# A change to a kernel

A Trainium2 kernel in Tile. Each change is traced through the code before it is run; then its result is given, and at the end why.

## The inputs

From the reference program:

~~~python
D_MODEL = 1024
BATCH = 1
SEQ = 256
DEPTH = 2
D_MIX = 2 * D_MODEL
SSD_WIDTH = D_MIX // 2
SSD_HEAD_DIM = 64
SSD_HEADS = SSD_WIDTH // SSD_HEAD_DIM
SSD_GROUPS = 2
SSD_STATE = 64
SSD_CONV = 4
SSD_CHUNK = 128
D_XBC = SSD_WIDTH + 2 * SSD_GROUPS * SSD_STATE
D_SSD_IN = SSD_WIDTH + D_XBC + SSD_HEADS
MLSTM_WIDTH = D_MIX // 4
MLSTM_HEAD_DIM = 128
MLSTM_HEADS = MLSTM_WIDTH // MLSTM_HEAD_DIM
MLSTM_CONV = 4
MLSTM_CHUNK = 128
D_MLSTM_IN = 2 * MLSTM_WIDTH + 2 * MLSTM_HEADS
RWKV_WIDTH = D_MIX // 4
RWKV_HEAD_DIM = 64
RWKV_HEADS = RWKV_WIDTH // RWKV_HEAD_DIM
RWKV_DECAY_RANK = 64
RWKV_AAA_RANK = 64
RWKV_GATE_RANK = 128
D_RWKV_IN = 3 * RWKV_WIDTH + RWKV_DECAY_RANK + RWKV_AAA_RANK + RWKV_GATE_RANK
D_IN = D_SSD_IN + D_MLSTM_IN + D_RWKV_IN
D_FF = 2816
FFN_HALF = 0.5
EPS = 1e-6
RWKV_GN_EPS = 64e-5
_first_inputs = first_inputs
_narrow_inputs = first_inputs
CTX_LEN = 256
GRID_W = 64
N_MIXERS = 2
FFN_DIM = 2816
N_FOURIER_GROUPS = 4
RET_HEADS = 4
N_MOD = 9
def setup_inputs(seed=0):
    out = dict(first_inputs(seed))
    for name, value in second_inputs(seed + 1).items():
        if name != "x":
            out[name + "_2"] = value
    return out
def setup_inputs(seed=0):
    import zlib
    import numpy as np
    out = dict(_drawn_inputs(seed))
    spreads = {}
    factors = {'ctx_2': 7.327,
     'c_ctx_2': 6.366,
     'ada_b_2': 8.0,
     'norm_g_2': 8.0,
     'final_g_2': 7.871,
     'four_b_2': 64.0,
     'ret_decay_2': 7.111}
    for name, (base, spread) in spreads.items():
        noise = np.random.default_rng([zlib.crc32(name.encode()), seed]).standard_normal(out[name].shape)
        drawn = base * np.exp(spread * noise) if base else spread * noise
        out[name] = jnp.asarray(drawn.astype(out[name].dtype))
    for name, factor in factors.items():
        out[name] = (out[name] * factor).astype(out[name].dtype)
    return out
~~~

## The kernel

This version passes the check below. Parts that the changes do not touch are left out, as marked.

~~~python
from contextlib import ExitStack, nullcontext
import numpy as np
import concourse.bass as bass
import concourse.tile as tile
from concourse import mybir
from concourse._compat import with_exitstack
F32 = mybir.dt.float32
F32R = mybir.dt.float32r
AF = mybir.ActivationFunctionType
ALU = mybir.AluOpType
PSUM = bass.MemoryType.PSUM
D = 1024
T = 256
NL = 2
FF = 2816
NF = FF // 128
EPS = 1e-6
GN_EPS = 64e-5
GROUPS = 4
RH = 4
def _cols_spec():
    s = []
# ... lines 23 to 39 left out
COL = {}
# ... lines 41 to 44 left out
NCOL = _n
Z0, XBC0, DT0, XM0, O0, IF0, RW0 = 0, 1024, 2304, 2320, 2832, 3344, 3352
WIN_TILES = [XBC0 + 128 * i for i in range(10)]
WIN_TILES += [Z0 + 128 * i for i in range(8)]
RW_ORDER = [12, 13]
# ... lines 50 to 53 left out
def _dft():
    n = np.arange(256)
    ang = 2.0 * np.pi * ((n[:, None] * n[None, :]) % 256) / 256.0
    return (np.cos(ang) / 16.0).astype(np.float32), (np.sin(ang) / 16.0).astype(np.float32)
# ... lines 58 to 77 left out
CONST_ORDER = ["ident", "blk", "ones", "neg", "tri", "m4", "lev", "i64"]
CONST_W = {"ident": 128, "blk": 128, "ones": 128, "neg": 128, "tri": 128, "m4": 128, "lev": 384, "i64": 64}
CONST_N = sum(CONST_W.values())
def _consts2():
    C, S = _dft()
# ... lines 83 to 91 left out
    col = np.tile(np.arange(64, dtype=np.float32), 4)
# ... lines 93 to 99 left out
class Stream:
    def __init__(self, nc, plan, praw, phi, bufs, raw_bufs):
        self.nc, self.plan, self.praw, self.phi = nc, plan, praw, phi
        self.bufs, self.raw_bufs = bufs, raw_bufs
        self.n_dma = self.n_split = self.n_get = 0
        self.raw, self.hl = {}, {}
        self.pool_every = 0
    def _dma(self):
        i = self.n_dma
        ap, n = self.plan[i]
        t = self.praw.tile([128, 1024], F32, name="wr", tag="wr", bufs=self.raw_bufs)
        self.nc.sync.dma_start(out=t[:, 0:n], in_=ap)
        self.raw[i] = t
        self.n_dma += 1
    def _split(self):
        i = self.n_split
        n = self.plan[i][1]
        t = self.raw.pop(i)
        hi = self.phi.tile([128, 1024], F32R, name="wh", tag="wh", bufs=self.bufs)
        lo = self.phi.tile([128, 1024], F32R, name="wl", tag="wl", bufs=self.bufs)
        self.nc.scalar.copy(out=hi[:, 0:n], in_=t[:, 0:n])
        eng = self.nc.gpsimd if self.pool_every and i % self.pool_every == 0 else self.nc.vector
        eng.tensor_sub(out=lo[:, 0:n], in0=t[:, 0:n], in1=hi[:, 0:n].bitcast(F32))
        self.hl[i] = (hi, lo)
        self.n_split += 1
    def ahead(self):
        lim = len(self.plan)
        while self.n_split < min(self.n_get + self.bufs, lim):
            while self.n_dma < min(self.n_split + self.raw_bufs, lim):
                self._dma()
            self._split()
        while self.n_dma < min(self.n_split + self.raw_bufs, lim):
            self._dma()
    def get(self, held=0):
        self.n_get -= held
        self.ahead()
        self.n_get += held
        r = self.hl.pop(self.n_get)
        self.n_get += 1
        return r
def drive(main, *sides, ratio=1):
    sides = [s for s in sides if s is not None]
    for _ in main:
        for _ in range(ratio):
            for s in list(sides):
                if next(s, sides) is sides:
                    sides.remove(s)
    while sides:
        for s in list(sides):
            if next(s, sides) is sides:
                sides.remove(s)
def run(gen):
    for _ in gen:
        pass
def chain(*gens):
    for g in gens:
        yield from g
class Kernel:
    def __init__(self, tc, a, out, dbg=None):
        self.tc, self.nc, self.a, self.out = tc, tc.nc, a, out
        self.dbg = dbg or (lambda *x: None)
        self.n_ada = 0
        self.n_first = 1000
        self.nf_up, self.nf_dn = 2, 2
        self.n_ssd, self.n_rw, self.n_ml = 0, 0, 0
    def mm(self, out, lhsT, rhs, start=True, stop=True):
        self.nc.tensor.matmul(out=out, lhsT=lhsT, rhs=rhs, start=start, stop=stop)
    def mm3(self, out, wh, wl, xh, xl, start, stop):
        self.mm(out, wh, xh, start, False)
        self.mm(out, wh, xl, False, False)
        self.mm(out, wl, xh, False, stop)
    def act(self, out, in_, func, **k):
        self.nc.scalar.activation(out=out, in_=in_, func=func, **k)
    def stt(self, out, in0, scalar, in1, op0, op1):
        return self.nc.vector.scalar_tensor_tensor(out, in0, scalar, in1, op0=op0, op1=op1)
    def tt(self, out, in0, in1, op, eng=None):
        return (eng or self.nc.vector).tensor_tensor(out, in0, in1, op=op)
    def ts(self, out, in0, s1, s2, op0, op1=None):
        k = {} if op1 is None else {"op1": op1}
        self.nc.vector.tensor_scalar(out, in0, s1, s2, op0=op0, **k)
    def split(self, full, hi, lo):
        self.nc.scalar.copy(out=hi, in_=full)
        self.tt(lo, full, hi.bitcast(F32), ALU.subtract)
    def col(self, name, i=0, n=1):
        o, w = COL[name]
        return self.cols[:, o + i:o + i + n]
    def cst(self, name):
        o = 0
        for k in CONST_ORDER:
            if k == name:
                return self.consts[:, o:o + CONST_W[k]]
            o += CONST_W[k]
    def sb(self, pool, shape, tag, bufs=1, dtype=F32):
        return pool.tile(shape, dtype, name=tag, tag=tag, bufs=bufs)
    def acc(self):
        return self.p_acc.tile([128, 512], F32, name="acc", tag="acc", bufs=self.n_acc)
    def misc(self):
        return self.p_acc.tile([128, 512], F32, name="m", tag="m", bufs=self.n_m)
    def rsqrt(self, out, v, n):
        self.tt(out, v, self.mhalf[:, 0:n], ALU.pow, eng=self.nc.gpsimd)
    def first(self):
        return self.tc.high_priority(offset=self.n_first)
    def norm_begin(self):
        return {"acc": self.sb(self.p_tmp, [128, T], "nacc", 3)}
    def norm_add(self, st, k, x, scale=1.0):
        if k == 0:
            self.act(st["acc"], x, AF.Square, scale=scale)
        else:
            q = self.sb(self.p_tmp, [128, T], "nsq", 2)
            self.act(q, x, AF.Square, scale=scale)
            if k < 7:
                self.tt(st["acc"], st["acc"], q, ALU.add)
            else:
                st["last"] = q
    def norm_rstd(self, st):
        ps = self.misc() if self.n_pn == 0 else self.p_acc.tile([128, 512], F32, name="pn", tag="pn", bufs=self.n_pn)
        ones = self.cst("ones")
        for t in range(2):
            c = slice(128 * t, 128 * t + 128)
            self.mm(ps[:, t:t + 1], st["acc"][:, c], ones[:, 0:1], True, False)
            self.mm(ps[:, t:t + 1], st["last"][:, c], ones[:, 0:1], False, True)
        v = self.sb(self.p_tmp, [128, 2], "nv", 2)
        r = self.sb(self.p_tmp, [128, 2], "nr", 2)
        with self.first():
            self.ts(v, ps[:, 0:2], 1.0 / D, EPS, ALU.mult, ALU.add)
            self.rsqrt(r, v, 2)
        yield
        for t in range(2):
            self.mm(ps[:, 256 + 128 * t:384 + 128 * t], r[:, t:t + 1].to_broadcast([128, 128]),
                    self.cst("ident"))
        st["rb"] = ps[:, 256:512]
        yield
    def norm_apply(self, st, xs, gain, shift, xh, xl):
        with self.first():
            for k in range(8):
                f = self.sb(self.p_nf, [128, T], "nf", 2)
                self.stt(f, xs[k], gain[:, k:k + 1], st["rb"], ALU.mult, ALU.mult)
                self.act(xh[k], f, AF.Identity, bias=shift[:, k:k + 1])
                self.stt(xl[k], f, shift[:, k:k + 1], xh[k].bitcast(F32), ALU.add, ALU.subtract)
    def by_k(self, ps, us, xh, xl, ks=range(8)):
        for k in ks:
            c = slice(128 * k, 128 * k + 128)
            for p, (wh, wl) in zip(ps, us):
                self.mm3(p, wh[:, c], wl[:, c], xh[k], xl[k], k == 0, k == 7)
    def ffn_post(self, f, gate, up, hh, hl, n, rb=None):
# ... lines 245 to 256 left out
    def hT(self, i):
        if i not in self.h_t:
            self.h_t[i] = (self.sb(self.p_ph, [128, 512], f"hh{i}", 1, F32R),
                           self.sb(self.p_ph, [128, 512], f"hl{i}", 1, F32R))
        return self.h_t[i]
    def ffn_256(self, xh, xl, resid, rb=None):
        W = self.W
# ... lines 264 to 291 left out
    def ada(self):
        nc = self.nc
        ident = self.cst("ident")
        raw = {}
        plan = [(l, g, k) for l in range(NL) for g in range(9) for k in range(8)]
        def load(i):
            if i < len(plan):
                l, g, k = plan[i]
                t = self.sb(self.p_ada, [128, 1024], "adaw", 2)
                nc.sync.dma_start(out=t, in_=self.a["ada"][l, g, k])
                raw[i] = t
        load(0)
        ps = None
        for i, (l, g, k) in enumerate(plan):
            load(i + 1)
            w = raw.pop(i)
            if k == 0:
                ps = self.p_acc.tile([128, 512], F32, name="pa", tag="pa", bufs=self.n_pa)
# ... lines 310 to 343 left out
    def fill(self, n, after=None):
        with self.tc.issue_after(after.ins) if after else nullcontext():
            for _ in range(n):
                if self.n_ada < self.ada_end:
                    next(self.ada_lane, None)
    def conv(self, l, i, ps, rb, pad, dst):
        nc = self.nc
        nc.gpsimd.memset(pad[:, 0:3], 0.0)
        self.tt(pad[:, 3:259], ps, rb, ALU.mult)
        ps = pad[:, 3:259]
        y = self.sb(self.p_a, [128, T], "cvy", 2)
        th = self.sb(self.p_a, [128, T], "cvt", 2)
        self.act(y, ps, AF.Identity, scale=self.col(f"conv{l}", 4 * i + 3), bias=self.col(f"convb{l}", i))
        for k in range(3):
            self.stt(y, pad[:, k:k + T], self.col(f"conv{l}", 4 * i + k), y, ALU.mult, ALU.add)
        self.act(th, y, AF.Tanh)
        self.stt(dst, th, 1.0, y, ALU.add, ALU.mult)
    def shift(self, l, i, ps, rb, dst):
        pad = self.sb(self.p_a, [128, 260], "pad", 2)
        self.nc.gpsimd.memset(pad[:, 0:1], 0.0)
        us = self.sb(self.p_a, [128, T], "cvy", 2)
        self.tt(us, ps, rb, ALU.mult)
        self.act(pad[:, 1:257], us, AF.Copy, scale=self.col(f"mu{l}", i))
        f = (lambda x: x) if len(dst.shape) == 2 else (lambda x: x.rearrange("p (c t) -> p c t", t=64))
        self.stt(dst, f(us), self.omm[l][:, i:i + 1], f(pad[:, 0:256]), ALU.mult, ALU.add)
    def rows(self, l, ps, rb, S):
        with self.tc.tile_pool(name=f"rows{l}", bufs=1, reuse_waits="tile") as P:
            yield from self.rows_(l, ps, rb, S, P)
        S["rows"] = True
    def rows_(self, l, ps, rb, S, P):
        nc, PA = self.nc, self.p_a
        ident, tri = self.cst("ident"), self.cst("tri")
        row = lambda tag: self.sb(P, [128, T], tag)
        R = S["R"] = {}
        x, li = row("rw0"), row("rw1")
        n, h16, h4 = slice(0, 68), slice(0, 16), slice(0, 4)
        self.tt(x[n], ps[n], rb[n], ALU.mult)
        self.act(li[h4], x[32:36], AF.Identity, bias=self.col(f"bias{l}")[32:36])
        self.ts(x[n], x[n], self.col(f"bias{l}")[n], self.col("sgn")[n], ALU.add, ALU.mult)
        yield
        yield
        pt = self.misc()
        for c in range(2):
            nc.tensor.transpose(pt[:, 68 * c:68 * c + 68], x[n, 128 * c:128 * c + 128], ident[n, n])
        xt = self.sb(P, [128, 2, 24], "xt")
        pv = pt[:, 0:136].rearrange("p (c n) -> p c n", c=2)
# ... lines 390 to 392 left out
        v = xt[:, :, 0:20]
        e = self.sb(PA, [128, 2, 20], "sp0")
        s, z, q = (small(f"sp{i}") for i in range(1, 4))
        self.stt(s, v, -1.0, v, ALU.mult, ALU.max)
        self.act(e, s, AF.Exp, scale=-1.0)
# ... lines 398 to 405 left out
        self.ts(s, v, 0.0, None, ALU.max)
        sp = e
        self.stt(sp, q, 2.0, s, ALU.mult, ALU.add)
        al = z
        self.tt(al[:, :, 0:16], sp[:, :, 0:16], self.aneg[l].unsqueeze(1).to_broadcast([128, 2, 16]), ALU.mult)
        self.ts(al[:, :, 16:20], sp[:, :, 16:20], -1.0, None, ALU.mult)
        yield
        pr, pf = self.misc(), self.misc()
        for c in range(2):
            cc = slice(128 * c, 128 * c + 128)
            self.mm(pr[h16, cc], al[:, c, 0:16], tri)
            self.mm(pf[h4, cc], al[:, c, 16:20], tri)
        for c in range(2):
            self.mm(pf[:, 256 + 20 * c:276 + 20 * c], tri, al[:, c, :])
        self.mm(pf[:, 296:312], self.cst("ones"), al[:, 0, 0:16])
        ecr = self.sb(PA, [128, 128], "ecr")
        self.act(ecr[h16], pr[h16, 128:256], AF.Exp)
        ach = self.sb(PA, [128, T], "rw6", 1, F32R)
        acl = self.sb(PA, [128, T], "rw7", 1, F32R)
        self.split(pr[h16, 0:256], ach[h16], acl[h16])
        pc = pf[:, 256:296].rearrange("p (c n) -> p c n", c=2)
        na = self.sb(PA, [128, 2, 16], "na")
        self.ts(na, pc[:, :, 0:16], -1.0, None, ALU.mult)
        de = self.sb(PA, [128, 16], "de")
        self.tt(de, pf[:, 296:312], na[:, 0, :], ALU.add)
        self.act(de, de, AF.Exp)
        gc = self.sb(self.p_ph, [128, 2, 4], "gcol")
        self.tt(gc, xt[:, :, 20:24], pc[:, :, 16:20], ALU.subtract)
        R.update(ach=ach, acl=acl, ecr=ecr, na=na, dt=sp, de=de, gc=gc)
        g = li
        self.tt(g[h4], li[h4], pf[h4, 0:256], ALU.subtract)
        bc, mx = row("rw2"), row("rw3")
        nc.scalar.copy(out=bc[h4], in_=pf[h4, 0:256])
        mp = self.sb(P, [128, 1], "mp")
        nc.vector.tensor_tensor_scan(mx[h4, 0:128], g[h4, 0:128], g[h4, 0:128], 0.0, op0=ALU.max, op1=ALU.max)
        self.tt(mp[h4], bc[h4, 127:128], mx[h4, 127:128], ALU.add)
        nc.vector.tensor_tensor_scan(mx[h4, 128:256], g[h4, 128:256], g[h4, 128:256], mp[h4], op0=ALU.max, op1=ALU.max)
        R4 = self.sb(self.p_ph, [128, 640], "r4")
        self.ts(R4[h4, 0:256], mx[h4], -1.0, None, ALU.mult)
        self.tt(bc[h4], bc[h4], mx[h4], ALU.add)
        self.act(R4[h4, 256:512], bc[h4], AF.Exp, scale=-1.0)
        self.act(R4[h4, 512:640], mx[h4, 128:256], AF.Exp, scale=-1.0, bias=mp[h4])
        R["R4"] = R4
        yield
    def win(self, l, xh, xl, rb, S):
        P, PA = self.p_ph, self.p_a
        W = self.W
        S["xs"] = self.sb(P, [128, 8, T], "xs")
        S["sz"] = self.sb(PA, [128, 8, T], "sz")
        S["xm"] = self.sb(P, [128, 4, 260], "xm")
        S["xc"] = self.sb(P, [128, 4, T], "xc")
        S["o"] = self.sb(P, [128, 4, T], "o")
        S["kr"] = self.sb(P, [128, 4, 4, 2, 64], "kr")
        S["v"] = self.sb(P, [128, 4, T], "v")
        S["wlal"] = self.sb(P, [128, T], "wlal")
        S["sg"] = self.sb(P, [128, T], "sg")
        S["bc"] = self.sb(PA, [128, 2, T], "bc")
        def prod(m):
            wh, wl = W.get()
            ps = self.acc()[0:m, 0:256]
            for k in range(8):
                c = slice(m * k, m * k + m)
                self.mm3(ps, wh[:, c], wl[:, c], xh[k], xl[k], k == 0, k == 7)
            return ps
        for i in range(10):
            ps = prod(128)
            pad = self.sb(PA, [128, 260], "pad", 2)
            self.conv(l, i, ps, rb, pad, S["xs"][:, i, :] if i < 8 else S["bc"][:, i - 8, :])
            yield
        rows = self.rows(l, prod(68), rb, S)
        next(rows)
        yield
        for i in range(8):
            ps = prod(128)
            next(rows, None)
            th = self.sb(PA, [128, T], "cvt", 2)
            u = self.sb(PA, [128, T], "cvy", 2)
            self.tt(u, ps, rb, ALU.mult)
            self.act(th, u, AF.Tanh, scale=0.5)
            self.stt(S["sz"][:, i, :], th, 1.0, u, ALU.add, ALU.mult)
            yield
        S["z"] = True
        us = self.sb(PA, [128, T], "cvt", 2)
        self.shift(l, 12, prod(128), rb, us)
        self.act(S["wlal"][0:64], us[0:64], AF.Tanh)
        self.nc.scalar.copy(out=S["wlal"][64:128], in_=us[64:128])
        yield
        us = self.sb(PA, [128, T], "cvt", 2)
        self.shift(l, 13, prod(128), rb, us)
        self.act(us, us, AF.Tanh, scale=0.5)
# ... lines 496 to 505 left out
        for i in range(4):
            u = self.sb(PA, [128, T], "cvy", 2)
            self.tt(u, prod(128), rb, ALU.mult)
            self.act(S["o"][:, i, :], u, AF.Tanh, scale=0.5)
            yield
        S["ml"] = True
    def ssd(self, l, S):
        nc = self.nc
        ident = self.cst("ident")
        while "rows" not in S:
            yield
        R = S["R"]
        xs, bc, sz = S["xs"], S["bc"], S["sz"]
        with self.tc.tile_pool(name=f"ssd{l}", bufs=1, reuse_waits="tile") as P:
            xdt = self.sb(self.p_ph, [128, 2, D], "xdt")
            for c in range(2):
                for q in range(2):
                    ps = self.misc()
                    for i in range(4):
                        nc.tensor.transpose(ps[:, 128 * i:128 * i + 128],
                                            xs[:, 4 * q + i, 128 * c:128 * c + 128], ident)
                    self.tt(xdt[:, c, 512 * q:512 * q + 512].rearrange("p (h e) -> p h e", e=64),
                            ps.rearrange("p (h e) -> p h e", e=64),
                            R["dt"][:, c, 8 * q:8 * q + 8].unsqueeze(2).to_broadcast([128, 8, 64]), ALU.mult)
                    yield
            xde = {}
            for g in range(2):
                xde[g] = self.sb(P, [128, 512], "xde", 2)
                self.tt(xde[g].rearrange("p (h e) -> p h e", e=64),
                        xdt[:, 0, 512 * g:512 * g + 512].rearrange("p (h e) -> p h e", e=64),
                        R["de"][:, 8 * g:8 * g + 8].unsqueeze(2).to_broadcast([128, 8, 64]), ALU.mult, eng=nc.gpsimd)
            cbT = self.sb(P, [128, 2, 2, 128], "cbT")
            ps = [self.misc(), self.misc()]
# ... lines 539 to 545 left out
            ps = self.misc()
            nc.tensor.transpose(ps[:, 0:128], bc[:, 0, 0:128], ident)
            btok = self.sb(P, [128, 128], "btok")
            nc.scalar.copy(out=btok, in_=ps[:, 0:128])
            ec = self.sb(P, [128, 8, 128], "ec")
            yield
            for q in range(2):
                ps = self.misc()
                for j in range(4):
                    for g in range(2):
                        h = 8 * g + 4 * q + j
                        self.mm(ps[64 * g:64 * g + 64, 128 * j:128 * j + 128],
                                ident[0:16, h:h + 1].to_broadcast([16, 64]), R["ecr"][0:16, :])
                self.tt(ec[:, 4 * q:4 * q + 4, :], ps.rearrange("p (a b) -> p a b", b=128),
                        bc[:, 1:2, 128:256].to_broadcast([128, 4, 128]), ALU.mult)
                yield
            st = self.sb(P, [128, 8, 64], "st")
            ps = self.misc()
            for g in range(2):
                self.mm(ps[64 * g:64 * g + 64, :], btok[:, 64 * g:64 * g + 64], xde[g])
            nc.scalar.copy(out=st.rearrange("p a b -> p (a b)"), in_=ps)
            yield
            accs = self.sb(P, [128, 2, T], "sacc")
            M = {}
            def mask(f):
                ps = self.misc()
                for e in range(2):
                    h = 2 * f + e
                    sel = self.identr[0:16, h:h + 1].to_broadcast([16, 128])
                    self.mm(ps[:, 256 * e:256 * e + 256], sel, R["ach"][0:16, :], True, False)
                    self.mm(ps[:, 256 * e:256 * e + 256], sel, R["acl"][0:16, :], False, False)
                    self.mm(ps[:, 256 * e:256 * e + 256], self.identr, self.negr, False, True)
                d = self.sb(P, [128, 2, 2, 128], "sd", 2)
                for e in range(2):
                    for c in range(2):
                        o = 256 * e + 128 * c
                        self.act(d[:, e, c, :], ps[:, o:o + 128], AF.Exp,
                                 bias=R["na"][:, c, 2 * f + e:2 * f + e + 1])
                self.tt(d, d, cbT[:, :, f // 4, :].unsqueeze(1).to_broadcast([128, 2, 2, 128]), ALU.mult)
                M[f] = d
            def out(f):
                d = M.pop(f)
                ps = self.misc()
                g = f // 4
                for e in range(2):
# ... lines 591 to 593 left out
                    self.mm(ps[oo, 0:128], xdt[:, 0, 64 * h:64 * h + 64], d[:, e, 0, :])
                    self.mm(ps[oo, 128:256], xdt[:, 1, 64 * h:64 * h + 64], d[:, e, 1, :], True, False)
                    gg = slice(64 * g, 64 * g + 64)
                    self.mm(ps[oo, 128:256], st[gg, j, :], ec[gg, j, :], False, True)
                t = self.sb(P, [128, T], "sy", 2)
                self.stt(t, xs[:, f, :], self.col(f"d{l}", f), ps[:, 0:256], ALU.mult, ALU.add)
                self.tt(sz[:, f, :], t, sz[:, f, :], ALU.mult, eng=nc.gpsimd)
                if f % 4 == 0:
                    self.act(accs[:, g, :], sz[:, f, :], AF.Square)
                else:
                    q = self.sb(P, [128, T], "sq", 2)
                    self.act(q, sz[:, f, :], AF.Square)
                    self.tt(accs[:, g, :], accs[:, g, :], q, ALU.add, eng=nc.gpsimd)
            mask(0)
            yield
# ... lines 609 to 617 left out
            for g in range(2):
                for t in range(2):
                    i = 2 * g + t
                    self.mm(ps[:, i:i + 1], accs[:, g, 128 * t:128 * t + 128], self.cst("ones")[:, 0:1])
            v = self.sb(P, [128, 4], "sv")
            r = self.sb(P, [128, 4], "sr")
# ... lines 624 to 627 left out
            for i in range(4):
                self.mm(ps[:, 128 * i:128 * i + 128], r[:, i:i + 1].to_broadcast([128, 128]), ident)
            S["ysh"] = self.sb(self.p_ph, [128, 8, T], "xs", 1, F32R)
            S["ysl"] = self.sb(self.p_ph, [128, 8, T], "xdt", 1, F32R)
            for f in range(8):
                q = self.sb(P, [128, T], "sy", 2)
                g = f // 4
                self.stt(q, sz[:, f, :], self.col(f"ssd_norm{l}", f), ps[:, 256 * g:256 * g + 256], ALU.mult, ALU.mult)
                self.split(q, S["ysh"][:, f, :], S["ysl"][:, f, :])
            S["ssd"] = True
            yield
    def mlstm(self, l, S):
        nc = self.nc
        ident = self.cst("ident")
        R = S["R"]
        gc, R4 = R["gc"], R["R4"]
        xm, xc = S["xm"], S["xc"]
        wm = self.mlw[l]
        with self.tc.tile_pool(name=f"ml{l}", bufs=1, reuse_waits="tile") as P:
            hs = self.sb(P, [128, 4, T], "hs")
            vs = self.sb(P, [128, 8], "vs")
            st = {}
            def s1(h):
                ps = self.misc()
                sel = ident[0:4, h:h + 1].to_broadcast([4, 128])
                self.mm(ps, sel, R4[0:4, 0:512], True, False)
                self.mm(ps[:, 0:256], self.identr, self.negr, False, True)
                wT = self.sb(P, [128, 2, 128], "wT")
                for c in range(2):
                    self.act(wT[:, c, :], ps[:, 128 * c:128 * c + 128], AF.Exp, bias=gc[:, c, h:h + 1])
                eb = self.sb(P, [128, T], "eb", 2)
                nc.scalar.copy(out=eb, in_=ps[:, 256:512])
                ps = self.misc()
                self.mm(ps[:, 0:256], wm[:, h, :], xc[:, h, :])
                self.mm(ps[:, 256:512], wm[:, 4 + h, :], xc[:, h, :])
                q = self.sb(P, [128, T], "q")
                k = self.sb(P, [128, T], "k")
                nc.scalar.copy(out=q, in_=ps[:, 0:256])
                self.act(k, ps[:, 256:512], AF.Copy, scale=128.0 ** -0.5)
                st[h] = dict(wT=wT, eb=eb, q=q, k=k)
            def s2(h):
                s = st[h]
                sel = ident[0:4, h:h + 1].to_broadcast([4, 128])
                ps = self.misc()
                for c in range(2):
                    self.mm(ps[:, 128 * c:128 * c + 128], xm[:, h, 3 + 128 * c:131 + 128 * c], wm[:, 8 + h, :])
                self.mm(ps[:, 256:384], xc[:, h, 0:128], wm[:, 4 + h, :])
                self.mm(ps[:, 384:512], sel, R4[0:4, 512:640])
                v = self.sb(P, [128, 2, 128], "v", 2)
                kt = self.sb(P, [128, 128], "kt", 2)
                qw = self.sb(P, [128, 128], "qw", 2)
                nc.scalar.copy(out=v.rearrange("p a b -> p (a b)"), in_=ps[:, 0:256])
                self.act(kt, ps[:, 256:384], AF.Copy, scale=128.0 ** -0.5)
                self.tt(qw, ps[:, 384:512], s["q"][:, 128:256], ALU.mult)
                ps = self.misc()
                for c in range(2):
                    cc = slice(128 * c, 128 * c + 128)
                    self.mm(ps[:, cc], s["k"][:, cc], s["q"][:, cc])
                p = self.sb(P, [128, 2, 128], "p", 2)
                self.tt(p.rearrange("p a b -> p (a b)"), ps[:, 0:256], s["wT"].rearrange("p a b -> p (a b)"), ALU.mult)
                vw = self.sb(P, [128, 130], "vw", 2)
                we = s["wT"][:, 0, 127:128]
                self.ts(vw[:, 0:128], v[:, 0, :], we, None, ALU.mult)
                nc.scalar.copy(out=vw[:, 128:130], in_=we.to_broadcast([128, 2]))
                s.update(v=v, kt=kt, qw=qw, p=p, vw=vw)
            def s3(h):
                s = st[h]
                ps = self.misc()
                self.mm(ps[:, 0:130], s["kt"], s["vw"])
                cs = self.sb(P, [128, 130], "cs", 2)
                nc.scalar.copy(out=cs, in_=ps[:, 0:130])
                s["cs"] = cs
            def s4(h):
                s = st.pop(h)
                ps = self.misc()
                for c in range(2):
                    o = slice(128 * c, 128 * c + 128)
                    self.mm(ps[:, o], s["v"][:, c, :], s["p"][:, c, :], True, c == 0)
                    if c:
                        self.mm(ps[:, o], s["cs"][:, 0:128], s["qw"], False, True)
                for c in range(2):
                    o = slice(256 + 128 * c, 384 + 128 * c)
                    self.mm(ps[:, o], self.cst("ones"), s["p"][:, c, :], True, c == 0)
                    if c:
                        self.mm(ps[:, o], s["cs"][:, 128:129].to_broadcast([128, 128]), s["qw"], False, True)
                den = self.sb(P, [128, T], "den")
                self.act(den, ps[:, 256:512], AF.Abs)
# ... lines 715 to 756 left out
    def rwkv(self, l, S):
        while "krv" not in S:
            yield
        pool = lambda n: self.tc.tile_pool(name=f"{n}{l}", bufs=1, side="right", reuse_waits="tile")
# ... lines 761 to 771 left out
    def rwkv_prep(self, l, S, PA, P):
        nc = self.nc
        ident, blk = self.cst("ident"), self.cst("blk")
        half = [slice(0, 64), slice(64, 128)]
        KAP = float(np.exp(-0.5)) / 2.0
# ... lines 777 to 780 left out
        r4 = lambda x: x.rearrange("p (c t) -> p c t", t=64)
# ... lines 782 to 840 left out
    def rwkv_main(self, l, S, PA, P):
        nc = self.nc
        ident, blk = self.cst("ident"), self.cst("blk")
# ... lines 844 to 850 left out
        def scores(p):
            for c in range(2):
                cg = 2 * p + c
                for e in range(2):
                    ps = self.misc()
                    for i in range(4):
                        self.mm(ps[:, 128 * i:128 * i + 128],
                                flat(bk[half[e], i, cg, :, :]), flat(ar[half[e], i, cg, :, :]))
                    self.tt(A4[p][:, c, e], ps.rearrange("p (a b) -> p a b", b=128),
                            self.cst("m4").unsqueeze(1).to_broadcast([128, 4, 128]), ALU.mult)
                    yield
# ... lines 862 to 878 left out
        def inverse(p):
            lev = self.cst("lev").rearrange("p (a b) -> p a b", b=64)
            N = lambda c, h: A4[p][half[h % 2], c, h % 2, h // 2, 0:64]
            Y = self.sb(P, [128, 8, 64], f"Y{p}")
            Tt = self.sb(P, [128, 8, 64], f"T{p}")
            G = self.sb(P, [128, 8, 64], f"G{p}")
# ... lines 885 to 1028 left out
    def go(self, lane, offset):
        if not offset:
            return next(lane, lane) is not lane
        with self.tc.high_priority(offset=offset):
            return next(lane, lane) is not lane
    def mixers(self, l, xh, xl, rb, feed):
        S = {}
        x = self.x
        def add(d, ps):
            self.tt(x[:, d, 0:T], ps, x[:, d, 0:T], ALU.add)
        def add_last(d, ps):
            add(d, ps)
            feed(d)
        S["resid"] = add_last
        with self.tc.tile_pool(name=f"mix{l}", bufs=1, reuse_waits="tile") as self.p_ph:
            rwkv = self.rwkv(l, S)
            with self.tc.tile_pool(name=f"mixa{l}", bufs=1, reuse_waits="tile") as self.p_a:
# ... lines 1046 to 1075 left out
    def xT(self, n):
        xh = self.sb(self.p_x, [128, 8, n], "xh", 1, F32R)
        xl = self.sb(self.p_x, [128, 8, n], "xl", 1, F32R)
        return xh, xl
# ... lines 1080 to 1082 left out
        def feed(d):
            if not ops:
                ops.extend(self.xT(T))
            x, g = self.x[:, d, 0:T], gain[:, d:d + 1]
            self.act(ops[0][:, d, :], x, AF.Copy, scale=g)
            self.stt(ops[1][:, d, :], x, g, ops[0][:, d, :].bitcast(F32), ALU.mult, ALU.subtract)
            self.norm_add(st, d, x)
        def rb():
            run(self.norm_rstd(st))
            r = self.sb(self.p_tmp, [128, T], "rb")
            self.nc.scalar.copy(out=r, in_=st["rb"])
            return [ops[0][:, k, :] for k in range(8)], [ops[1][:, k, :] for k in range(8)], r
        return feed, rb
    def block1(self):
        x = self.x
        feed, rb = self.feeder(self.col("ffn1_norm0", 0, 8))
        for k in range(8):
            feed(k)
        def resid(d, ps):
            self.stt(x[:, d, 0:T], ps, 0.25, x[:, d, 0:T], ALU.mult, ALU.add)
            feed(d)
        for l in range(NL):
# ... lines 1105 to 1107 left out
            with self.tc.tile_pool(name=f"f1{l}", bufs=1, reuse_waits="tile") as self.p_ph:
# ... lines 1109 to 1120 left out
            with self.tc.tile_pool(name=f"f2{l}", bufs=1, reuse_waits="tile") as self.p_ph:
# ... lines 1122 to 1124 left out
    def start2(self):
# ... lines 1126 to 1128 left out
        def feed(d):
            self.norm_add(s1, d, x[:, d, 0:T])
            self.norm_add(s2, d, x[:, d, 0:T], scale=g[:, d:d + 1])
# ... lines 1132 to 1136 left out
        def ctx():
            for k in range(8):
                self.norm_add(st, k, self.xs[1][:, k, :])
                yield
            yield from self.norm_lane(st, 1, self.mod0, *self.x2)
        def lat():
            ps = self.acc()
            ones, ident = self.cst("ones"), self.cst("ident")
            for i, st in enumerate((s1, s2)):
                for t in range(2):
                    c, o = slice(128 * t, 128 * t + 128), slice(2 * i + t, 2 * i + t + 1)
                    self.mm(ps[:, o], st["acc"][:, c], ones[:, 0:1], True, False)
                    self.mm(ps[:, o], st["last"][:, c], ones[:, 0:1], False, True)
            v = self.sb(self.p_tmp, [128, 2], "nv", 2)
            w = self.sb(self.p_tmp, [128, 2], "nw")
# ... lines 1152 to 1162 left out
            for i in (2, 3, 0, 1):
                self.mm(ps[:, 128 * i:128 * i + 128], r[:, i:i + 1].to_broadcast([128, 128]), ident)
            xh, xl = self.x2
            c = slice(0, 256)
# ... lines 1167 to 1173 left out
    def setup(self, P):
        nc, a = self.nc, self.a
        self.consts = self.sb(P, [128, CONST_N], "consts")
        self.cols = self.sb(P, [128, NCOL], "cols")
        x = lambda k, n: nc.sync.dma_start(out=self.x[:, k:k + n, :], in_=a["x"][:, k:k + n, :])
        x(0, 2)
        nc.sync.dma_start(out=self.cols, in_=a["cols"])
        self.W._dma()
        x(2, 3)
        self.W._dma()
        x(5, 3)
        nc.sync.dma_start(out=self.consts, in_=a["k_consts"])
        self.mhalf = self.sb(P, [128, 16], "mhalf")
        nc.gpsimd.memset(self.mhalf, -0.5)
    def setup1(self, P):
        nc, a = self.nc, self.a
        self.identr = self.sb(P, [128, 128], "identr", 1, F32R)
        nc.scalar.copy(out=self.identr, in_=self.cst("ident"))
        self.negr = self.sb(P, [128, 2, 128], "negr", 1, F32R)
        nc.scalar.copy(out=self.negr, in_=self.cst("neg").unsqueeze(1).to_broadcast([128, 2, 128]))
        self.omm, self.ka5, self.kab, self.aneg = [], [], [], []
        o = COL["conv0"][0]
        n = COL["mu0"][0] - o
        self.ts(self.cols[:, o:o + n], self.cols[:, o:o + n], 0.5, None, ALU.mult)
        o = COL["w00"][0]
        n = COL["ka0"][0] - o
        self.ts(self.cols[:, o:o + n], self.cols[:, o:o + n], 0.5, None, ALU.mult)
        for l in range(NL):
            t = self.sb(P, [128, 14], f"omm{l}")
            self.ts(t, self.col(f"mu{l}", 0, 14), -1.0, 1.0, ALU.mult, ALU.add)
            self.omm.append(t)
# ... lines 1205 to 1226 left out
    def layer_weights(self, P, l):
        nc, a = self.nc, self.a
        self.mlw[l] = self.sb(P, [128, 12, 128], "mlw")
        nc.sync.dma_start(out=self.mlw[l], in_=a["mlw"][l])
        self.rww[l] = self.sb(P, [128, 512], "rww")
        nc.sync.dma_start(out=self.rww[l], in_=a["rww"][l])
        self.rwg[l] = self.sb(P, [128, 512], "rwg")
        nc.sync.dma_start(out=self.rwg[l], in_=a["rwg"][l])
    def tick(self):
        for g in list(self.lanes):
            if next(g, self) is self:
                self.lanes.remove(g)
    def finish(self, g):
        while g in self.lanes:
            self.tick()
    def mod(self, l, j, mixer=False):
        m = self.m_cols[l]
        print("MOD", l, j, self.n_ada)
# ... lines 1245 to 1247 left out
        for s in range(2):
# ... lines 1249 to 1252 left out
            self.stt(a, m[:, 24 * j + 8:24 * j + 16, s], 1.0, self.col(f"norm_g{l}", 8 * j, 8), ALU.add, ALU.mult)
            self.ts(g, m[:, 24 * j + 16:24 * j + 24, s], 1.0 if mixer else 0.25, None, ALU.mult)
            r.append((a, m[:, 24 * j:24 * j + 8, s], g))
        return r
    def norm_lane(self, st, s, mod, xh, xl):
        yield from self.norm_rstd(st)
        c = slice(256 * s, 256 * s + 256)
        ks = range(8)
        self.norm_apply(st, [self.xs[s][:, k, :] for k in ks], mod[s][0], mod[s][1],
                        [xh[:, k, c] for k in ks], [xl[:, k, c] for k in ks])
        yield
    def start_norm(self, st, s, mod, x2):
        g = self.norm_lane(st[s], s, mod, *x2)
        self.lanes.append(g)
        return g
    def ffn_512(self, x2, lanes, mod, order, done):
        W = self.W
# ... lines 1270 to 1274 left out
        def gate_up(ps, us, cc):
            h, lo = [xh[:, k, cc] for k in range(8)], [xl[:, k, cc] for k in range(8)]
            ps = [p[:, cc] for p in ps]
            if us:
                self.by_k(ps, us, h, lo, range(4))
                self.tick()
                self.by_k(ps, us, h, lo, range(4, 8))
            else:
                for part in range(2):
                    self.by_k(ps[part:part + 1], [W.get()], h, lo)
        def post(f, ps):
            hh, hl = self.hT(f % 11)
            return self.ffn_post(f, ps[0], ps[1], hh, hl, 512)
        def down(ps, us, cc):
            f = 0
            for q, n in enumerate((6, 5)):
                wh, wl = us[q] if us else W.get()
                for i in range(n):
                    hh, hl = self.hT(f)
                    w = slice(128 * i, 128 * i + 128)
                    self.mm3(ps, wh[:, w], wl[:, w], hh[:, cc], hl[:, cc], f == 0, f == 10)
                    f += 1
        def resid(s, d, ps, last):
            x = self.xs[s][:, d, :]
            r = self.stt(x, ps, mod[s][2][:, d:d + 1], x, ALU.mult, ALU.add)
            if last:
                self.norm_add(st[s], d, x)
            return r
# ... lines 1303 to 1341 left out
    def fourier(self, x2, lanes, mod, done):
# ... lines 1343 to 1346 left out
        P = self.p_ph
# ... lines 1348 to 1354 left out
        Z = {}
# ... lines 1356 to 1368 left out
        def stage2(s, g):
            Zh, Zl = Z.pop((s, g))
            for d in range(2):
                ps = self.acc()[:, 0:256]
                for n in range(2):
                    for q in range(2):
                        w = slice(256 * q + 128 * d, 256 * q + 128 * d + 128)
                        r = slice(512 * q, 512 * q + 256)
                        self.mm3(ps, Zh[:, n, w], Zl[:, n, w], dh[:, n, r], dl[:, n, r],
                                 n == 0 and q == 0, n == 1 and q == 1)
                hh, hl = self.hT(2 * g + d)
                self.split(ps, hh[:, cols[s]], hl[:, cols[s]])
# ... lines 1381 to 1391 left out
        def prod(ps, u, cc):
            wh, wl = u
            for k in range(8):
                hh, hl = self.hT(k)
                w = slice(128 * k, 128 * k + 128)
                self.mm3(ps, wh[:, w], wl[:, w], hh[:, cc], hl[:, cc], k == 0, k == 7)
        def resid(s, d, ps):
            x = self.xs[s][:, d, :]
            t = self.sb(P, [128, T], "frt", 2)
            self.act(t, ps, AF.Identity, scale=mod[s][2][:, d:d + 1], bias=gb[s][:, d:d + 1])
            self.tt(x, x, t, ALU.add)
            self.norm_add(st[s], d, x)
# ... lines 1404 to 1421 left out
    def retention(self, x2, lanes, mod, done):
        nc, W = self.nc, self.W
        xh, xl = x2
        P = self.p_ph
# ... lines 1426 to 1440 left out
        def rotate(ps1, ps2, cs, hi, lo, c):
            t = [self.sb(P, [128, T], f"rt{i}") for i in range(2)]
            for a, b, op, i in ((ps1, ps2, ALU.subtract, 0), (ps2, ps1, ALU.add, 1)):
                self.tt(t[0], a, cs[:, 0, :], ALU.mult)
                self.tt(t[1], b, cs[:, 1, :], ALU.mult)
                self.tt(t[0], t[0], t[1], op)
                self.split(t[0], hi[:, i, c], lo[:, i, c])
        def feat(ps, u, cc, start=0):
            wh, wl = u
            for k in range(8):
                w = slice(128 * k, 128 * k + 128)
                self.mm3(ps, wh[:, w], wl[:, w], xh[:, k, cc], xl[:, k, cc], k == 0, k == 7)
        H = {}
        def project(h):
# ... lines 1455 to 1477 left out
            E = [self.sb(P, [128, 2, 256], f"De{i}") for i in range(2)]
# ... lines 1479 to 1483 left out
            E = [self.sb(P, [128, 2, 256], f"De{i}") for i in range(2)]
# ... lines 1485 to 1567 left out
        def resid(last):
            def f(d, ps):
                x = self.xs[0][:, d, :]
                self.stt(x, ps, gate[:, d:d + 1], x, ALU.mult, ALU.add)
                if last:
                    self.norm_add(st[0], d, x)
            return f
# ... lines 1575 to 1578 left out
        for h in range(RH):
            run(scores(h))
            att = attend(h)
            if h < RH - 1:
                drive(project(h + 1), att)
            else:
                drive(att, last)
            last = self.wout(*H.pop(("y", h)), 4, resid(h == RH - 1))
# ... lines 1587 to 1589 left out
    def block2(self):
# ... lines 1591 to 1596 left out
        for l in range(NL):
            for j in range(3):
                if l == 1 and j == 2:
                    self.finish(lanes[0])
                    nxt = None
                    fin = self.norm_begin()
                    def resid(d, ps):
                        x = self.xs[0][:, d, :]
                        self.stt(x, ps, mod[0][2][:, d:d + 1], x, ALU.mult, ALU.add)
                        self.norm_add(fin, d, x)
                    ks = range(8)
                    with self.tc.tile_pool(name="ph9", bufs=1, reuse_waits="tile") as self.p_ph:
                        run(self.ffn_256([x2[0][:, k, lat] for k in ks], [x2[1][:, k, lat] for k in ks], resid))
                    continue
                if (l, j) == (1, 1):
                    run(self.ada_lane)
                    self.end_sums()
                nl, nj = (l, j + 1) if j < 2 else (l + 1, 0)
                nx2 = []
                cur, cx2 = mod, x2
                lat = slice(0, 256)
                def done(s, st_):
                    if not nx2:
                        nx2.extend((self.xT(512), self.mod(nl, nj, nj == 1)))
                    lanes[s] = self.start_norm(st_, s, nx2[1], nx2[0])
                with self.tc.tile_pool(name=f"ph{l}{j}", bufs=1, reuse_waits="tile") as self.p_ph:
                    if j != 1:
                        self.ffn_512(cx2, list(lanes), cur, order, done)
                    elif l == 0:
                        self.fourier(cx2, list(lanes), cur, done)
                    else:
                        self.retention(cx2, list(lanes), cur, done)
                if l == 0 and j == 1:
                    self.end_dft()
                order = (0, 1)
                x2, mod = nx2
                self.dbg(f"b2{l}{j}", self.xs[0])
        run(self.norm_rstd(fin))
        g = self.col("final_g", 0, 8)
        for k in range(8):
            o = self.sb(self.p_nf, [128, T], "nf", 2)
            self.stt(o, self.x[:, k, :], g[:, k:k + 1], fin["rb"], ALU.mult, ALU.mult)
            self.nc.sync.dma_start(out=self.out[:, k, :], in_=o)
def _dn(n0, half, d):
    return [(half, d, 0, 6), (half, d, 6, 5)]
def tile_plan(a):
    p1, p2 = [], []
    def gu(p, i):
        for u in range(2 * NF):
            p.append((a["gu"][i, u], 1024))
    def dn(p, i, half, d):
        for f0, n in ((0, 6), (6, 5)):
            p.append((a["dn"][i, half, d, :, 128 * f0:128 * f0 + 128 * n], 128 * n))
    def ffn(p, i):
        gu(p, i)
        for d in range(8):
            for half in range(2):
                dn(p, i, half, d)
    for l in range(NL):
        ffn(p1, 2 * l)
        for i in range(len(WIN_TILES)):
            if i == 10:
                p1.append((a["wsm"][l], 8 * 68))
            p1.append((a["win"][l, i], 1024))
        p1 += [(a["wout"][l, i], 1024) for i in range(16)]
        ffn(p1, 2 * l + 1)
    for l in range(NL):
        for j in range(2):
            i = 4 + 2 * l + j
            if l == 1 and j == 1:
                ffn(p2, i)
                continue
            for half in range(2):
                for u in range(NF * half, NF * half + NF):
                    p2.append((a["gu"][i, u], 1024))
                for d in range(8):
                    dn(p2, i, half, d)
            if j == 0 and l == 0:
                p2 += [(a["four"][d], 1024) for d in range(8)]
            elif j == 0:
                for h in range(RH + 1):
                    if h < RH:
                        p2 += [(a["rin"][h, u], 1024) for u in range(12)]
                    if h:
                        p2 += [(a["rout"][h - 1, u], 1024) for u in range(4)]
    return p1, p2
@with_exitstack
def tile_two_blocks(ctx: ExitStack, tc: tile.TileContext, a: dict, out: bass.AP, dbg=None, upto=None):
    K = Kernel(tc, a, out, dbg)
    nc = tc.nc
    if 1:
        p1, p2 = tile_plan(a)
        glob = ctx.enter_context(tc.tile_pool(name="glob", bufs=1))
# ... lines 1690 to 1696 left out
        with ExitStack() as es:
            pool = lambda n, **k: es.enter_context(tc.tile_pool(name=n, bufs=1, reuse_waits="tile", **k))
# ... lines 1699 to 1704 left out
            def open2():
                p2 = ctx.enter_context(tc.tile_pool(name="p2", bufs=1, side="right", reuse_waits="tile"))
                K.p_x = K.p_nf = p2
                c = K.sb(p2, [128, 8, T], "ctx")
                nc.sync.dma_start(out=c, in_=a["ctx"])
                K.xs = [K.x, c]
# ... lines 1711 to 1714 left out
        with ExitStack() as es:
            pool = lambda n, **k: es.enter_context(tc.tile_pool(name=n, bufs=1, reuse_waits="tile", **k))
# ... lines 1717 to 1720 left out
            pd = es_dft.enter_context(tc.tile_pool(name="dft", bufs=1, reuse_waits="tile"))
# ... lines 1722 to 1727 left out
            K.p_sums = es_sums.enter_context(tc.tile_pool(name="sums", bufs=1, side="right", reuse_waits="tile"))
# ... lines 1729 to 1784 left out
    def put(name, v):
        o, w = COL[name]
        assert v.shape == (128, w), (name, v.shape)
        c[:, o:o + w] = v
    def rows(*parts):
        v = np.zeros((128, 1), np.float32)
        for r0, p in parts:
            v[r0:r0 + len(p), 0] = p
        return v
# ... lines 1794 to 1819 left out
def kernel(**inputs):
# ... lines 1821 to 1824 left out
    a = {n: nc.dram_tensor(n, v.shape, mybir.dt.from_np(v.dtype), kind="ExternalInput").ap()
         for n, v in arrays.items()}
    out = nc.dram_tensor("out", (128, 8, T), F32, kind="ExternalOutput").ap()
# ... lines 1828 to 1833 left out
~~~

## The check

Each version is built for the chip and then run in the instruction-level simulator with its race detector on. The run must end, and the outputs must be finite and agree with the reference within bounds. A version can fail by a data race, a semaphore race, a deadlock, NaN or inf, wrong values, a read of memory that it has not written, or a refusal by the build. The simulator fills memory that was never written with NaN and refuses most reads of bytes that still belong to an earlier tile. Tile gives a tile its slot at its first write; tiles of one tag take their slots in the order in which the code first writes them, while other ready work may be reordered; a deadlock over slots is found when the kernel is built. The race detector takes semaphore waits and drains, with what follows from them, as order. Queue order serves between TensorE's matmuls and transposes, except in the row-tile case below; on another engine it does not order a compute instruction's write after an earlier compute instruction's read, whatever the distance. It also counts as data races, when nothing orders them, two engines on one PSUM bank and 32-partition quadrant, reads included; two matmuls from different row tiles of one tiling mode into one bank and quadrant; and two Pool instructions in which different Q7 cores both read or both write the same 16 partitions, the cores being counted from each operand's start partition. A wait on an engine's compute instruction covers its earlier compute instructions. Most reads of SBUF or PSUM bytes last written under another tensor's name are refused, padding included.

## Change 1, to the kernel above

~~~diff
--- before.py
+++ after.py
@@ -420,9 +420,9 @@
         self.mm(pf[:, 296:312], self.cst("ones"), al[:, 0, 0:16])
         ecr = self.sb(PA, [128, 128], "ecr")
         self.act(ecr[h16], pr[h16, 128:256], AF.Exp)
-        ach = self.sb(PA, [128, T], "rw6", 1, F32R)
-        acl = self.sb(PA, [128, T], "rw7", 1, F32R)
-        self.split(pr[h16, 0:256], ach[h16], acl[h16])
+        acs = self.sb(PA, [128, T], "rw6", 1, F32R)
+        nc.gpsimd.memset(acs[0:48], 0.0)
+        self.split(pr[h16, 0:256], acs[h16], acs[32:48])
         pc = pf[:, 256:296].rearrange("p (c n) -> p c n", c=2)
         na = self.sb(PA, [128, 2, 16], "na")
         self.ts(na, pc[:, :, 0:16], -1.0, None, ALU.mult)
@@ -431,7 +431,7 @@
         self.act(de, de, AF.Exp)
         gc = self.sb(self.p_ph, [128, 2, 4], "gcol")
         self.tt(gc, xt[:, :, 20:24], pc[:, :, 16:20], ALU.subtract)
-        R.update(ach=ach, acl=acl, ecr=ecr, na=na, dt=sp, de=de, gc=gc)
+        R.update(acs=acs, ecr=ecr, na=na, dt=sp, de=de, gc=gc)
         g = li
         self.tt(g[h4], li[h4], pf[h4, 0:256], ALU.subtract)
         bc, mx = row("rw2"), row("rw3")
@@ -440,12 +440,15 @@
         nc.vector.tensor_tensor_scan(mx[h4, 0:128], g[h4, 0:128], g[h4, 0:128], 0.0, op0=ALU.max, op1=ALU.max)
         self.tt(mp[h4], bc[h4, 127:128], mx[h4, 127:128], ALU.add)
         nc.vector.tensor_tensor_scan(mx[h4, 128:256], g[h4, 128:256], g[h4, 128:256], mp[h4], op0=ALU.max, op1=ALU.max)
-        R4 = self.sb(self.p_ph, [128, 640], "r4")
+        R4 = self.sb(P, [128, 640], "r4")
         self.ts(R4[h4, 0:256], mx[h4], -1.0, None, ALU.mult)
         self.tt(bc[h4], bc[h4], mx[h4], ALU.add)
         self.act(R4[h4, 256:512], bc[h4], AF.Exp, scale=-1.0)
         self.act(R4[h4, 512:640], mx[h4, 128:256], AF.Exp, scale=-1.0, bias=mp[h4])
-        R["R4"] = R4
+        Rs = self.sb(self.p_ph, [128, 640], "r4s", 1, F32R)
+        nc.gpsimd.memset(Rs[0:36], 0.0)
+        self.split(R4[h4], Rs[h4], Rs[32:36])
+        R["R4"] = Rs
         yield
     def win(self, l, xh, xl, rb, S):
         P, PA = self.p_ph, self.p_a
@@ -571,9 +574,8 @@
                 ps = self.misc()
                 for e in range(2):
                     h = 2 * f + e
-                    sel = self.identr[0:16, h:h + 1].to_broadcast([16, 128])
-                    self.mm(ps[:, 256 * e:256 * e + 256], sel, R["ach"][0:16, :], True, False)
-                    self.mm(ps[:, 256 * e:256 * e + 256], sel, R["acl"][0:16, :], False, False)
+                    sel = self.sel[0:48, h:h + 1].to_broadcast([48, 128])
+                    self.mm(ps[:, 256 * e:256 * e + 256], sel, R["acs"][0:48, :], True, False)
                     self.mm(ps[:, 256 * e:256 * e + 256], self.identr, self.negr, False, True)
                 d = self.sb(P, [128, 2, 2, 128], "sd", 2)
                 for e in range(2):
@@ -649,8 +651,8 @@
             st = {}
             def s1(h):
                 ps = self.misc()
-                sel = ident[0:4, h:h + 1].to_broadcast([4, 128])
-                self.mm(ps, sel, R4[0:4, 0:512], True, False)
+                sel = self.sel[0:36, h:h + 1].to_broadcast([36, 128])
+                self.mm(ps, sel, R4[0:36, 0:512], True, False)
                 self.mm(ps[:, 0:256], self.identr, self.negr, False, True)
                 wT = self.sb(P, [128, 2, 128], "wT")
                 for c in range(2):
@@ -667,12 +669,12 @@
                 st[h] = dict(wT=wT, eb=eb, q=q, k=k)
             def s2(h):
                 s = st[h]
-                sel = ident[0:4, h:h + 1].to_broadcast([4, 128])
+                sel = self.sel[0:36, h:h + 1].to_broadcast([36, 128])
                 ps = self.misc()
                 for c in range(2):
                     self.mm(ps[:, 128 * c:128 * c + 128], xm[:, h, 3 + 128 * c:131 + 128 * c], wm[:, 8 + h, :])
                 self.mm(ps[:, 256:384], xc[:, h, 0:128], wm[:, 4 + h, :])
-                self.mm(ps[:, 384:512], sel, R4[0:4, 512:640])
+                self.mm(ps[:, 384:512], sel, R4[0:36, 512:640])
                 v = self.sb(P, [128, 2, 128], "v", 2)
                 kt = self.sb(P, [128, 128], "kt", 2)
                 qw = self.sb(P, [128, 128], "qw", 2)
@@ -1189,6 +1191,8 @@
         nc, a = self.nc, self.a
         self.identr = self.sb(P, [128, 128], "identr", 1, F32R)
         nc.scalar.copy(out=self.identr, in_=self.cst("ident"))
+        self.sel = self.sb(P, [128, 16], "sel", 1, F32R)
+        self.tt(self.sel[0:48], self.cst("ident")[0:48, 0:16], self.cst("ident")[0:48, 32:48], ALU.add)
         self.negr = self.sb(P, [128, 2, 128], "negr", 1, F32R)
         nc.scalar.copy(out=self.negr, in_=self.cst("neg").unsqueeze(1).to_broadcast([128, 2, 128]))
         self.omm, self.ka5, self.kab, self.aneg = [], [], [], []
~~~

### Trace

1. Hunks in order.
   - `rows_`: `ach`/`acl` (PA tags `rw6`, `rw7`, F32R, [128,256]) become one `acs` (tag `rw6`). Pool memset on partitions 0-47, high part to 0-15, low part to 32-47.
   - `R.update` carries `acs`.
   - `R4` moves from `p_ph` to rows pool `P` (tag `r4`, 2560 B). New `Rs` in `p_ph` (tag `r4s`, F32R, 2560 B), memset on 0-35, high part 0-3, low part 32-35. `R["R4"]` is now `Rs`.
   - `mask`: two K=16 matmuls become one with K=48.
   - `s1`, `s2`: selector from `self.sel[0:36]`, moving operand `R4[0:36]`.
   - `setup1`: `self.sel` [128,16] F32R, 64 B, written on 0-47.

2. Is `sel` the right matrix? It is `ident[0:48, 0:16] + ident[0:48, 32:48]`. Row r, column c holds 1 where r = c or r = 32 + c. Row 0 gives column 0. Rows 16-31 give nothing in columns 0-15, since the second slice needs r from 32 to 47. Row 32 gives column 0 and row 47 gives column 15. No entry is 2, and 1 and 0 are exact in F32R. Column h therefore adds rows h and 32+h.

3. `mask` for f=0, e=0: h=0, selects rows 0 and 32, high plus low. For f=3, e=1: h=7, rows 7 and 39. For f=7, e=1: h=15, rows 15 and 47. Sum equals the old pair of matmuls. The stationary operand is [48,128], the moving one [48,256], both F32R and starting at partition 0. Output is 256 fp32 columns, half a bank.

4. Who writes acs rows 16-31 and, in `Rs`, rows 4-31? A zero in the selector would not hide a NaN, so these bytes matter. `nc.gpsimd.memset(acs[0:48], 0.0)` covers 256 columns of 0-47, and `memset(Rs[0:36], 0.0)` covers all 640 columns of 0-35. Both go through the same tile name as the readers. Rows 48 and up, or 36 and up, are not read. Closed.

5. Does the memset land before the split writes? Pool writes 0-47; ScalarE then writes 0-15 and VectorE writes 32-47. These are accesses of one tile on different engines, and overlapping writes are recorded as dependencies with semaphores. The low-part write also reads `hi.bitcast(F32)`, which waits for the ScalarE copy. Each matmul depends on all three writers. Pool touches SBUF only, which the engine permits. Each memset is one Pool instruction starting at partition 0, so no second Pool access with shifted cores appears.

6. Legality of the shifted low part. `self.tt(lo, full, hi...)` with `lo = acs[32:48]`, `full = pr[0:16]` in PSUM and `hi = acs[0:16]` in SBUF. One PSUM tensor input and one SBUF input, both at partition 0; output starts at 32. For `Rs`, inputs are `R4[0:4]` and `Rs[0:4]`, both SBUF in quadrant 0, output at 32. The Trainium skill's VectorE page ties the build refusal and the hang to two SBUF inputs in different start quadrants; the output's quadrant only decides whether an instruction is held. No such pair exists here. Sizes are equal: 16 against 16, 4 against 4.

7. Is a Pool memset with an F32R output accepted? The Trainium skill does not say. The output is 4 bytes wide and 0.0 has the same bits in both formats. F32R outputs from ScalarE and VectorE are already used, but no printed line memsets an F32R tile. This stays a residual build risk, not a finding.

8. Values in `mlstm`. Before, `R4[0:4]` and `ident` were F32. Now both operands are F32R, with the high part rounded by the copy and the low part carrying the remainder, as in `split`. The sum is within rounding of fp32. Columns: `0:256` negative maximum, `256:512` and `512:640` the exponentials; all three are written on rows 0-3 of `R4` before `self.split(R4[h4], Rs[h4], Rs[32:36])`. Head h=0 picks rows 0 and 32; h=3 picks 3 and 35, inside 0-35.

9. PSUM flags. In `mask`, e=0 is start True/stop False, then the `identr` matmul False/True; e=1 starts only after. Its start clears bits of the bank, but the e=0 group is complete, and data remains. `s1`: a 512-column F32R matmul fills exactly 2048 B, one bank, then `negr` adds on 0:256, where bits are set. `s2` writes 384:512 as its own group after the others.

10. Row tiles. K=48 and K=36 start at row 0, as K=16 and K=4 did. The other matmuls in these banks are K=128 from row 0, so no two row tiles of one mode meet in a bank here. The `out` banks with `st[gg, ...]` at row 64 are other `misc` tiles; bank reuse waits for the ScalarE or VectorE readers, which waited for the matmuls.

11. Lifetimes and slots. `R4` in `P` has its last printed reader, the split, before the final `yield`; the pool closes after that and the tile is not exported. `Rs` lives in `p_ph`, which encloses `mlstm`. Tag `r4s` has one tile per layer pool, so no slot cycle. `sel` is made in `setup1` beside `identr`, in the same pool `P`, so it lives as long as `identr`, which these stages already read.

12. Space. PA loses 1024 B, `p_ph` is unchanged at 2560 B, rows pool gains 2560 B, the setup pool 64 B. The rows pool is about 7 KiB from printed tags, and `ssd{l}`, opened only after `S["rows"]`, holds about 22 KiB (`xde` 4, `ec` 4, `sd` 4, others). The peak there is not raised by `rows`. Whether `rw7`, `r4` or `ach` is named in the left-out parts of `ssd`, `mlstm`, `rwkv` or `mixers` is not visible; nothing is guessed.

13. Weighing. No certain fault was met. The riskiest new access is the read of gap rows 16-31 in `R["acs"][0:48, :]`, closed by `nc.gpsimd.memset(acs[0:48], 0.0)`. Next comes the acceptance of an F32R memset by the build, which remains open. The forecast is that the version passes, with a build refusal as the main alternative.

Verdict before the run: it passes the check (chance of passing: 75 in 100).

### Result

The version was refused by the build.

~~~text
AssertionError: memset: ap has dtype dt.float32r, which MEMSET cannot write (the compiler back end fails NEFF generation with NCC_IXCG864, an ISA check); memset a float32 bitcast of the access pattern instead, ap.bitcast(dt.float32), which fills it with the constant's float32 bits (a float32r matmul truncates the low 12 mantissa bits of whatever the tile holds)
  line 1049, in mixers: for i, _ in enumerate(self.win(l, xh, xl, rb, S)):
  line 483, in win: next(rows, None)
  line 371, in rows: yield from self.rows_(l, ps, rb, S, P)
  line 424, in rows_: nc.gpsimd.memset(acs[0:48], 0.0)
~~~

## Trying a fix

Step 7 left this fault open as a build risk. The message confirms it: MEMSET cannot write `dt.float32r`, and line 424, `nc.gpsimd.memset(acs[0:48], 0.0)`, does so. `memset(Rs[0:36], 0.0)` repeats the slip; both need a float32 bitcast.

~~~diff
--- before.py
+++ after.py
@@ -422,5 +422,5 @@
         self.act(ecr[h16], pr[h16, 128:256], AF.Exp)
         acs = self.sb(PA, [128, T], "rw6", 1, F32R)
-        nc.gpsimd.memset(acs[0:48], 0.0)
+        nc.gpsimd.memset(acs[0:48].bitcast(F32), 0.0)
         self.split(pr[h16, 0:256], acs[h16], acs[32:48])
         pc = pf[:, 256:296].rearrange("p (c n) -> p c n", c=2)
@@ -447,5 +447,5 @@
         self.act(R4[h4, 512:640], mx[h4, 128:256], AF.Exp, scale=-1.0, bias=mp[h4])
         Rs = self.sb(self.p_ph, [128, 640], "r4s", 1, F32R)
-        nc.gpsimd.memset(Rs[0:36], 0.0)
+        nc.gpsimd.memset(Rs[0:36].bitcast(F32), 0.0)
         self.split(R4[h4], Rs[h4], Rs[32:36])
         R["R4"] = Rs
~~~

Both memsets now write float32, on the same bytes of the same tiles, and zero has the same bits in both formats. The gap rows 16-31 and 4-31 stay written, and the later splits still wait for the zeros. The remaining risks are the 2560 bytes that `R4` adds to the rows pool against 1024 saved in `PA`, and a reader of the old names in left-out lines. A pass is likely. Chance of passing: 80 in 100.

The patched version passed the check.

The run confirms the cause: with both memsets on a `bitcast(F32)` view the build goes through and the outputs agree, though the patched version was not run on a chip. The patch cures the fault and gives up nothing of the change. The two hunks were run only together, so neither is proven alone. The space and the left-out readers named as risks did not fail the check.

## Why change 1 failed

The message states the rule: MEMSET does not write float32r. The dtype of the access pattern decides; element width and the value filled in do not. Before the change, the K=4 matmuls with the F32 selector and the two K=16 matmuls read only rows that were written, so `rows_` had no gap to fill and no memset on an F32R tile. The bitcast view fills the same bytes, and the bits of 0.0 lose nothing to truncation.

On a chip. The build refuses this version, so no program exists and nothing reaches a chip.

The trace in hindsight. Step 7 asked the right question, "Is a Pool memset with an F32R output accepted?", and left it open as "a residual build risk, not a finding". Its support was that the output is 4 bytes wide, that 0.0 has the same bits in both formats, and that ScalarE and VectorE already write F32R. None of these settles which dtypes MEMSET accepts. Step 13 ranked the risk second and forecast a pass.

The printed kernel gave a warning, and step 7 noted part of it: no printed line memsets an F32R tile. Its printed memsets go to F32 tiles: `pad[:, 0:3]`, `pad[:, 0:1]` and `self.mhalf`. The F32R constants `identr` and `negr` are made by a copy instead, as in `nc.scalar.copy(out=self.negr, ...)`.

Steps 4 and 5 hold: the zeros are needed, and they land before the splits. The patched version keeps both points and passes.

To carry over. When a change adds a memset on a tile declared float32r, check the dtype of the access pattern given to it: the build refuses float32r there and accepts the `bitcast(F32)` view of the same bytes. Equal width or equal bits of the constant do not settle whether an instruction accepts a dtype.
